# A change to a kernel

A Trainium2 kernel in Tile. Each change is traced through the code before it is run; then its result is given, and at the end why.

## The inputs

From the reference program:

~~~python
D_MODEL = 1024
BATCH = 1
SEQ = 1024
DEPTH = 1
D_MIX = 2 * D_MODEL
ATTN_WIDTH = D_MIX // 2
SB_HEAD_DIM = 64
SB_HEADS = ATTN_WIDTH // SB_HEAD_DIM
SB_BLOCK = 128
SSD_WIDTH = D_MIX - ATTN_WIDTH
SSD_HEAD_DIM = 64
SSD_HEADS = SSD_WIDTH // SSD_HEAD_DIM
SSD_GROUPS = 2
SSD_STATE = 128
SSD_CONV_K = 4
SSD_CHUNK = 128
SSD_CONV_CH = SSD_WIDTH + 2 * SSD_GROUPS * SSD_STATE
IN_SPLITS = (ATTN_WIDTH, ATTN_WIDTH, ATTN_WIDTH, SSD_WIDTH, SSD_WIDTH,
             SSD_GROUPS * SSD_STATE, SSD_GROUPS * SSD_STATE, SSD_HEADS)
D_IN = sum(IN_SPLITS)
MEM_LEN = 256
XA_HEADS = 4
XA_HEAD_DIM = D_MODEL // XA_HEADS
D_FF = 2816
EPS = 1e-6
kernel_name = "hybrid_sb_ssd_macaron_layer"
_drawn_inputs = setup_inputs
def setup_inputs(seed: int = 0) -> dict:
    key = jax.random.key(seed)
    ks = iter(jax.random.split(key, 40))
    def w(shape, fan_in):
        return jax.random.normal(next(ks), (DEPTH,) + shape, jnp.float32) * fan_in ** -0.5
    def gain(n):
        return 1.0 + 0.02 * jax.random.normal(next(ks), (DEPTH, n), jnp.float32)
    x = jax.random.normal(next(ks), (BATCH, SEQ, D_MODEL), jnp.float32)
    mem = jax.random.normal(next(ks), (BATCH, MEM_LEN, D_MODEL), jnp.float32)
    dt0 = jnp.exp(jax.random.uniform(next(ks), (DEPTH, SSD_HEADS), jnp.float32,
                                     math.log(1e-3), math.log(1e-1)))
    dt_bias = dt0 + jnp.log(-jnp.expm1(-dt0))
    a_log = jnp.log(jax.random.uniform(next(ks), (DEPTH, SSD_HEADS), jnp.float32, 1.0, 16.0))
    return {
        "x": x, "mem": mem,
        "ffn1_pre_g": gain(D_MODEL),
        "ffn1_w_gu": w((D_MODEL, 2 * D_FF), D_MODEL),
        "ffn1_w_down": w((D_FF, D_MODEL), D_FF),
        "ffn1_post_g": gain(D_MODEL),
        "mix_pre_g": gain(D_MODEL),
        "w_in": w((D_MODEL, D_IN), D_MODEL),
        "conv_w": w((SSD_CONV_K, SSD_CONV_CH), SSD_CONV_K),
        "conv_b": 0.02 * jax.random.normal(next(ks), (DEPTH, SSD_CONV_CH), jnp.float32),
        "dt_bias": dt_bias,
        "a_log": a_log,
        "d_skip": 1.0 + 0.1 * jax.random.normal(next(ks), (DEPTH, SSD_HEADS), jnp.float32),
        "ssd_norm_g": gain(SSD_WIDTH),
        "attn_norm_g": gain(ATTN_WIDTH),
        "w_out": w((D_MIX, D_MODEL), D_MIX),
        "mix_post_g": gain(D_MODEL),
        "xa_pre_g": gain(D_MODEL),
        "mem_g": gain(D_MODEL),
        "xa_wq": w((D_MODEL, D_MODEL), D_MODEL),
        "xa_wkv": w((D_MODEL, 2 * D_MODEL), D_MODEL),
        "xa_wo": w((D_MODEL, D_MODEL), D_MODEL),
        "xa_post_g": gain(D_MODEL),
        "ffn2_pre_g": gain(D_MODEL),
        "ffn2_w_gu": w((D_MODEL, 2 * D_FF), D_MODEL),
        "ffn2_w_down": w((D_FF, D_MODEL), D_FF),
        "ffn2_post_g": gain(D_MODEL),
    }
def setup_inputs(seed=0):
    import zlib
    import numpy as np
    out = dict(_drawn_inputs(seed))
    spreads = {}
    factors = {'ffn1_pre_g': 3.666,
     'ffn1_post_g': 5.249,
     'mix_pre_g': 3.197,
     'conv_b': 3.94,
     'ssd_norm_g': 5.686,
     'attn_norm_g': 5.826,
     'mix_post_g': 4.117,
     'xa_pre_g': 4.922,
     'mem_g': 3.336,
     'xa_post_g': 17.598,
     'ffn2_pre_g': 30.755,
     'ffn2_post_g': 45.034,
     'd_skip': 8.0}
    for name, (base, spread) in spreads.items():
        noise = np.random.default_rng([zlib.crc32(name.encode()), seed]).standard_normal(out[name].shape)
        drawn = base * np.exp(spread * noise) if base else spread * noise
        out[name] = __import__('jax').numpy.asarray(drawn.astype(out[name].dtype))
    for name, factor in factors.items():
        out[name] = (out[name] * factor).astype(out[name].dtype)
    return out
~~~

## The kernel

This version passes the check below. Parts that the changes do not touch are left out, as marked.

~~~python
from contextlib import ExitStack, contextmanager
import numpy as np
import concourse.bacc as bacc
import concourse.bass as bass
import concourse.tile as tile
from concourse import mybir
from concourse.bass_utils import run_bass_kernel_spmd
F32 = mybir.dt.float32
F32R = mybir.dt.float32r
BF16 = mybir.dt.bfloat16
AF = mybir.ActivationFunctionType
ALU = mybir.AluOpType
AX = mybir.AxisListType
PSUM = bass.MemoryType.PSUM
P = 128
S = 1024
H = 512
KT = 8
D_MODEL = 1024
NFF = 22
MEM = 256
# ... lines 22 to 29 left out
PCOL = {}
# ... lines 31 to 36 left out
class Kern:
# ... lines 38 to 40 left out
        self.clock = 0.0
# ... lines 42 to 49 left out
    def t(self, pool, shape, dt, tag, bufs=None):
        kw = {} if bufs is None else {"bufs": bufs}
        return pool.tile(shape, dt, tag=tag, name=self.nm(tag), **kw)
    @contextmanager
    def pools(self, tag, left, right):
        with ExitStack() as st:
            def pool(n, **kw):
                return st.enter_context(
                    self.tc.tile_pool(name=self.nm(tag + n), bufs=1, reuse_waits="tile", **kw)
                )
            yield [pool(n) for n in left] + [pool(n, side="right") for n in right] + [pool("ps", space=PSUM)]
    def par(self, name, i=0, n=1):
        c, _ = PCOL[name]
        return self.params[:, c + i : c + i + n]
# ... lines 64 to 81 left out
    def kp(self, inst):
        if self.inlater:
            self.tc.keep_in_program_order(inst)
    def run_later(self, upto):
        self.inlater = True
        self.later.sort(key=lambda x: x[0])
        while self.later and self.later[0][0] <= upto:
            self.later.pop(0)[1]()
        self.inlater = False
    def mm(self, out, lhsT, rhs, start, stop):
# ... lines 92 to 99 left out
    def tr(self, out, src, ident=None):
        self._pe(self.nc.tensor.transpose(out, src, self.ident if ident is None else ident), 109.0)
    @contextmanager
    def pinned(self, at):
        self.floating = []
        yield
        if self.floating:
            self.pins.append((at, self.floating[0]))
        self.floating = None
    @staticmethod
    def run_all(gen):
        for _ in gen:
            pass
    def merge(self, a, ta, b, tb):
        ca = cb = 0.0
        live = [True, True]
        while live[0] or live[1]:
            i = 0 if live[0] and (not live[1] or ca * tb <= cb * ta) else 1
            t0 = self.clock
            try:
                next((a, b)[i])
            except StopIteration:
                live[i] = False
            d = self.clock - t0
            if i == 0:
# ... lines 125 to 136 stand in the diff
        lo = self.t(self.wp, [P, KT, P], F32R, "wlo", bufs=3)
        self.split(hi, lo, raw)
        return hi, lo
    def wstream(self, srcs, ahead=1):
# ... lines 141 to 146 left out
    def split(self, hi, lo, src, eng=None):
# ... lines 148 to 151 left out
    def mm3(self, ps, pairs, first=True, last=True):
        n = len(pairs)
        for i, (wh, wl, xh, xl) in enumerate(pairs):
            self.mm(ps, wh, xh, first and i == 0, False)
            self.mm(ps, wh, xl, False, False)
            self.mm(ps, wl, xh, False, last and i == n - 1)
    def proj(self, w, hh):
        wh, wl = w
        ps = self.t(self.mmp, [P, H], F32, "mm")
# ... lines 161 to 166 left out
    def kvproj(self, w, mh, ml):
        wh, wl = w
        ps = self.t(self.mmp, [P, H], F32, "mm")[:, 0:MEM]
# ... lines 170 to 184 left out
    def rms_cols(self, groups, c, ones=None, r2=None):
        nc = self.nc
        ps = self.t(self.msp, [P, H], F32, "ms", bufs=1)
        nb = 0
        for g, accs in enumerate(groups):
            w = ones[g] if isinstance(ones, list) else self.ones if ones is None else ones
            for b in range(accs[0].shape[1] // P):
                for i, acc in enumerate(accs):
                    self.mm(
                        ps[:, nb : nb + 1], acc[:, b * P : (b + 1) * P], w, i == 0, i == len(accs) - 1
                    )
                nb += 1
        if r2 is not None:
            self.kp(nc.vector.tensor_tensor(out=c, in0=ps[:, 0:nb], in1=r2, op=ALU.mult))
            self.kp(nc.vector.tensor_tensor(out=c, in0=c, in1=r2, op=ALU.mult))
            self.kp(nc.scalar.activation(c, c, AF.Sqrt, bias=self.eps))
        else:
            self.kp(nc.scalar.activation(c, ps[:, 0:nb], AF.Sqrt, bias=self.eps))
        self.kp(nc.vector.reciprocal(c, c))
        if r2 is not None:
            self.kp(nc.vector.tensor_tensor(out=c, in0=c, in1=r2, op=ALU.mult))
    def rms_rows(self, c, r):
        nc = self.nc
        pool, tag = self.msp, "ms"
        nb = c.shape[1]
        dg = self.t(self.tp, [P, 4, P], F32, "dg", bufs=1)
        self.kp(
            nc.vector.tensor_tensor(
                out=dg[:, 0:nb, :], in0=self.ident[:, :].unsqueeze(1).to_broadcast([P, nb, P]),
                in1=c.unsqueeze(2).to_broadcast([P, nb, P]), op=ALU.mult,
            )
        )
# ... lines 217 to 222 stand in the diff
            self.kp(nc.scalar.square(accs[i], src))
        else:
            sq = self.t(self.tp, [P, H], F32, f"sq{i % 2}")[:, 0 : src.shape[-1]]
# ... lines 226 to 264 stand in the diff
        accs2 = []
        def presum(d):
            if d == 0:
                accs2.extend(self.new_accs())
            self.sumsq(accs2, d, self.F[hh][d])
        T0 = self.clock
        if step is None:
            with self.pinned(T0 + 2500):
                cols()
            with self.pinned(T0 + 6000):
# ... lines 275 to 286 stand in the diff
            q.append((t, lambda d=d: apply(d)))
            if out is None:
# ... lines 289 to 297 stand in the diff
        self.run_later(float("inf"))
        self.R[hh], self.C[hh] = self.next_norm
    def pre(self, hh, accs, t1, t2):
        c = self.t(self.rp, [P, 4], F32, f"cpre{hh}", bufs=2)
        r = self.t(self.rp, [P, H], F32, f"rpre{hh}", bufs=1)
        with self.pinned(t1):
            self.rms_cols([accs], c)
# ... lines 305 to 347 stand in the diff
                t = self.t(sp, [P, H], F32, "ft", bufs=2)
                nc.vector.tensor_tensor(out=t, in0=ps, in1=self.R[hh], op=ALU.mult)
                nc.scalar.activation(t, t, AF.Silu)
                return t
            def up(t, ps):
                nc.vector.tensor_tensor(out=t, in0=t, in1=ps, op=ALU.mult)
# ... lines 354 to 370 left out
            W = [(wgu[i], g) for i in idx]
            act = {}
            if begin is None:
                W = self.wstream(W)
                nxt = {}
                for hh in range(2):
                    one(0, hh, act)
                    one(1, hh, act)
# ... lines 379 to 389 stand in the diff
                    act[(0, hh)] = up(t, self.proj_now(w[1], hh))
                    ts.append(gate(self.proj_now(w[2], hh), hh))
                W = self.wstream(W[3:])
                w = next(W)
                for hh in range(2):
                    act[(1, hh)] = up(ts[hh], self.proj_now(w, hh))
            for b in range(1, NB - 1):
# ... lines 397 to 399 left out
                else:
                    both(0, act)
                    self.down([(wdn[b - 1], prev)], [0, 1], b == 1)
                both(1, act)
            prev = act
            act = {}
            one(0, 0, act)
            one(1, 0, act)
            last = [(wdn[NB - 2], prev), (wdn[NB - 1], act)]
# ... lines 409 to 429 stand in the diff
        with self.pools("ss", ["a"], ["b"]) as (ep, sp, pp):
            def evac(ps, u, hh):
                nc.vector.tensor_tensor(out=u[:, hh * H : (hh + 1) * H], in0=ps, in1=self.R[hh], op=ALU.mult)
            def conv(u, ti, out):
                nc.scalar.activation(
                    out, u, AF.Identity, scale=self.par("conv_w", 4 * ti + 3), bias=self.par("conv_b", ti)
# ... lines 436 to 457 left out
            def dt_weights():
                raw = self.t(ep, [P, KT, 16], F32, "dtraw")
# ... lines 460 to 594 left out
            def chunk(qd, c, St, ed, xdt, M, CE, xdec):
                xs, Bl = env["x", qd], env["g", qd // 2][2]
                cs = slice(c * P, (c + 1) * P)
# ... lines 598 to 638 left out
            ready, yacc = [], []
# ... lines 640 to 647 left out
            def gate(qd):
                xs, zs = env["x", qd], env["z", qd]
                silu(zs)
                for hh in range(2):
                    hsl = slice(hh * H, (hh + 1) * H)
                    for i in range(2):
                        o = zs[i][:, hsl]
                        nc.gpsimd.tensor_tensor(out=o, in0=o, in1=xs[i][:, hsl], op=ALU.mult)
                        nc.sync.dma_start(out=self.mix_d[8 + 2 * qd + i][:, hsl], in_=o)
                        if qd % 2 == 0 and i == 0:
                            nc.scalar.square(yacc[hh], o)
                        else:
                            sq = self.t(self.tp, [P, H], F32, f"sq{i}")
                            nc.scalar.square(sq, o)
                            nc.vector.tensor_tensor(out=yacc[hh], in0=yacc[hh], in1=sq, op=ALU.add)
            def group_norm(gr):
                c = self.norm_c[gr] = self.t(self.rp, [P, 8], F32, f"cy{gr}")
                self.rms_cols([[y] for y in yacc], c, ones=self.ones512)
            def mem_prep():
                mh = [self.t(sp, [P, 4, MEM], F32R, "xs", bufs=4) for _ in range(2)]
                ml = [self.t(ep, [P, 4, MEM], F32R, "u", bufs=2) for _ in range(2)]
                keep = self.t(sp, [P, S], F32, "Ct", bufs=2)
                acc, rm = keep[:, 0:MEM], keep[:, MEM : 2 * MEM]
                for q in range(2):
                    raw = self.t(self.wp, [P, 4, MEM], F32, "wraw", bufs=2)
                    nc.sync.dma_start(out=raw, in_=ap["memT"][:, 4 * q : 4 * q + 4, :])
                    for i in range(4):
                        if q == 0 and i == 0:
                            nc.scalar.square(acc, raw[:, 0, :])
                        else:
                            sq = self.t(self.tp, [P, H], F32, f"sq{i % 2}")[:, 0:MEM]
# ... lines 679 to 682 left out
            def keys(n0, n1):
                mh, ml, acc, rm = env["mem"]
                if n0 == 0:
                    self.mem_c = self.t(self.rp, [P, 2], F32, "cmem")
                    self.rms_cols([[acc]], self.mem_c)
                    yield
                for n in range(n0, n1):
                    ps = yield from self.kvproj(next(W), mh, ml)
                    if n == 0:
                        self.rms_rows(self.mem_c[:, :], rm)
                    t = self.t(self.tp, [P, H], F32, "sq0")[:, 0:MEM]
                    nc.vector.tensor_tensor(out=t, in0=ps, in1=rm, op=ALU.mult)
                    i = n % 2
                    if i == 0:
                        env["ko"] = self.t(sp, [P, 4, MEM], F32R, "Bt")
# ... lines 698 to 707 stand in the diff
                [(ap["w_ssd"][i], g) for i in range(24)] + [(ap["w_kv"][i], gm) for i in range(8)]
            )
            def fill_some(gen, n):
                for _ in range(n):
                    next(gen)
                    yield
            def inproj():
                for kind, n in (
                    ("x", 1), ("z", 0), ("bc", 1), ("x", 2), ("z", 1), ("x", 3), ("z", 2), ("z", 3)
                ):
# ... lines 718 to 721 left out
                    elif kind == "x":
                        for i in range(2):
                            out.append((yield from conv_tile(next(W), 2 * n + i, "xs", 4)))
                        silu(out)
                    else:
                        out.append((yield from conv_tile(next(W), 9, "Bt", 1)))
                        out.append((yield from conv_tile(next(W), 11, "Ct", 2)))
                        silu(out)
                    env[kind, n] = out
                    if (kind, n) == ("z", 2):
                        env["mem"] = mem_prep()
                yield from keys(0, 5)
            us = [self.t(ep, [P, S], F32, "u", bufs=2) for _ in range(2)]
            us.append(self.t(sp, [P, S], F32, "Ct", bufs=2))
            us.append(self.t(sp, [P, S], F32, "xs", bufs=4))
            outs = [
                self.t(sp, [P, S], F32, tag, bufs=n) for tag, n in (("Bt", 1), ("Ct", 2), ("xs", 4), ("xs", 4))
            ]
            dtT = self.t(ep, [P, S], F32, "zs", bufs=3)[0:32, :]
            dtw = dt_weights()
            for i in range(4):
                evac(self.proj_now(next(W), 0), us[i], 0)
# ... lines 744 to 755 left out
            def first():
                env["dt"] = dt_sums(*dt_wide)
                yield
                env["g", 0] = yield from bc(*outs[0:2])
            for _ in range(14):
                next(fill)
            self.merge(first(), 3800, fill_some(fill, 14), 1730 * 14 / 2)
            self.merge(chunks(), 68000, fill, 130000)
            gates()
            self.run_all(keys(5, 8))
            group_norm(1)
    def attention(self):
        nc, ap = self.nc, self.ap
        g = self.par("mix_pre_g", 0, 8)
        with self.pools("at", ["o", "a"], []) as (op, sp, pp):
            turn = [0]
            def tr_tile(shape):
                turn[0] = (turn[0] + 1) % 3
                if turn[0]:
                    return self.t(pp, shape, F32, "tr", bufs=2)
                return self.t(self.msp, shape, F32, "ms", bufs=1)
            oacc = self.t(op, [P, H], F32, "oacc")
            gm = self.par("mem_g", 0, 8)
            W = self.wstream(
# ... lines 780 to 782 left out
            def inproj(p):
                Q = [self.t(sp, [P, S], F32R, "q", bufs=3) for _ in range(2)]
                K = [self.t(sp, [P, S], F32R, "k", bufs=3) for _ in range(2)]
                V = [self.t(sp, [P, 8, P], F32R, "v", bufs=3) for _ in range(2)]
# ... lines 787 to 792 left out
                def vtr(hh, t):
# ... lines 794 to 796 left out
                    src = ps[:, :, :].rearrange("p j (a d) -> p a j d", a=2)
# ... lines 798 to 826 left out
                last = self.proj(wk, 1)
# ... lines 828 to 868 left out
            def finish(p, a, c, av):
                both = self.t(self.tp, [P, H], F32, "sq0")
                tl, o = both[0:64, 0:256], both[0:64, 256:512]
                rows, cols = slice(c // 2 * 64, c // 2 * 64 + 64), slice(c % 2 * 256, c % 2 * 256 + 256)
                acc, sq = oacc[rows, cols], both[rows, 0:256]
                nc.scalar.copy(tl, av[64:128, :])
                nc.vector.tensor_tensor(out=o, in0=av[0:64, :], in1=tl, op=ALU.add)
                csl = slice(c * 256, (c + 1) * 256)
                nc.sync.dma_start(out=self.mix_d[p][a * 64 : a * 64 + 64, csl], in_=o)
                if p == 0 and a == 0:
                    nc.scalar.square(acc, o)
                else:
                    nc.scalar.square(sq, o)
                    nc.gpsimd.tensor_tensor(out=acc, in0=acc, in1=sq, op=ALU.add)
            box = {}
            def transpose(p, a, c, A, jj):
                edge = jj == c
                tr = tr_tile([P, 4, P])
                ath = self.t(sp, [P, 4, P], F32R, "ath", bufs=4)
                atl = self.t(sp, [P, 4, P], F32R, "atl", bufs=4)
                first = 1 if edge else 0
                if edge:
                    for x in (ath, atl):
                        nc.gpsimd.memset(x[:, 0, :].bitcast(F32), 0.0)
                for n in range(first, 4):
                    b = 2 * jj + 1 - n // 2
                    self.tr(tr[:, n, :], A[n % 2][:, b * P : (b + 1) * P])
                self.split(ath[:, first:4, :], atl[:, first:4, :], tr[:, first:4, :])
                def prod():
                    V = heads[p][2][a]
                    if jj == 0:
                        box["av"] = self.t(self.mmp, [P, H], F32, "mm")[:, 0:256]
                    av = box["av"]
                    for j in range(2):
                        x = slice(2 - 2 * j, 4 - 2 * j)
                        for src in (ath, atl):
                            self.mm(
                                av, V[:, 2 * jj + j, :], src[:, x, :].rearrange("p a b -> p (a b)"),
                                jj == 0 and j == 0 and src is ath, edge and j == 1 and src is atl,
                            )
                    if edge:
                        finish(p, a, c, av)
                return prod
# ... lines 912 to 917 left out
            def values(p, a, c, A):
                for jj in range(c + 1):
                    prods.append((p, transpose(p, a, c, A, jj)))
                    yield
                    yield from drain(3)
# ... lines 923 to 929 left out
            def mem_prep():
                m = [self.t(sp, [P, 4, MEM], F32R, t, bufs=n) for t, n in (("q", 3), ("k", 3), ("v", 3), ("ql", 2))]
                for q in range(2):
                    for i in range(2):
                        raw = self.t(sp, [P, 2, MEM], F32, "ev", bufs=2)
# ... lines 935 to 937 left out
            def memory_values(mh, ml):
# ... lines 939 to 941 left out
                for n in range(8):
# ... lines 943 to 946 left out
                    if n > 0:
                        vout(*pend_v.pop(0))
                        yield
                vout(*pend_v.pop(0))
            pend_v = []
            def vout(n, t):
                pt = tr_tile([P, 2, P])
                for m in range(2):
                    self.tr(pt[:, m, :], t[:, m * P : (m + 1) * P])
# ... lines 956 to 965 stand in the diff
                yield from drain(0)
            self.run_all(inproj(0))
            for p in range(7):
                self.merge(units(p), 24000, inproj(p + 1), 32500)
            mem, last = mem_prep(), tail()
            while not pend or pend[0][0] < 7 or any(p < 7 for p, _ in prods):
                next(last)
            self.merge(last, 22000, memory_values(*mem), 18000)
# ... lines 974 to 976 left out
    def mix_out(self):
        nc, ap = self.nc, self.ap
        with self.pools("mo", ["r", "a"], ["f"]) as (rp, sp, fp0, dnp):
# ... lines 980 to 983 left out
            W = self.wstream(
# ... lines 985 to 987 left out
            def load(kt, hh):
                raw = self.t(sp, [P, H], F32, "oraw", bufs=4)
                nc.sync.dma_start(out=raw, in_=self.mix_d[kt][:, hh * H : (hh + 1) * H])
                hi = self.t(sp, [P, H], F32R, "ohi", bufs=10)
                lo = self.t(sp, [P, H], F32R, "olo", bufs=10)
                self.split(hi, lo, raw)
                return hi, lo
# ... lines 995 to 1009 left out
            for n, (hh, part) in enumerate(passes):
# ... lines 1011 to 1013 left out
                for d0 in range(0, 8, 2):
                    ws = [next(W), next(W)]
                    ps = {}
                    for kk in range(2):
                        for j in range(2):
                            if kk == 0 or part:
                                ps[j] = self.t(dnp, [P, H], F32, "dn", bufs=4)
                            for k in range(4 * kk, 4 * kk + 4):
                                wh, wl = ws[j]
# ... lines 1023 to 1028 left out
                            F = self.F[hh][d0 + j]
                            if part and kk == 0:
                                nc.vector.tensor_tensor(out=F, in0=ps[j], in1=R[0], op=ALU.mult)
                            else:
                                t = self.t(self.tp, [P, H], F32, "sq0")
                                nc.vector.tensor_tensor(out=t, in0=ps[j], in1=R[1 if part else 2], op=ALU.mult)
                                nc.gpsimd.tensor_tensor(out=F, in0=F, in1=t, op=ALU.add)
                    prefetch(n + 1, d0)
                    prefetch(n + 1, d0 + 1)
                if n == 1:
# ... lines 1039 to 1049 stand in the diff
        with self.pools("xf", ["a", "b"], []) as (sp, sp2, pp):
            wq = [(ap["w_q"][i], g) for i in range(8)]
# ... lines 1052 to 1061 stand in the diff
                q[s] = []
                for i in range(2):
                    ps = yield from self.proj(next(W), hh)
                    hi = self.t(sp, [P, H], F32R, "qh", bufs=4)
                    lo = self.t(sp, [P, H], F32R, "ql", bufs=4)
                    self.split(hi, lo, ps)
                    q[s].append((hi, lo))
            def scores(s):
# ... lines 1070 to 1076 left out
                for tb in range(4):
# ... lines 1078 to 1080 left out
                    st = self.t(sp, [P, 2], F32, "st", bufs=4)
# ... lines 1082 to 1090 left out
            def values(s):
                VH, VL = V[s]
                pT = [[self.t(sp, [P, H], F32R, f"pt{n}{m}", bufs=1) for m in range(2)] for n in range(2)]
                for tp in range(2):
                    tr = self.t(pp, [P, 2, 256], F32, "tr", bufs=1)
# ... lines 1096 to 1120 left out
            def out_part(ps, w, hh, k0, k1):
                for k in range(k0, k1):
                    self.mm3(ps, [(w[0][:, k, :], w[1][:, k, :], *o[hh][k])], k == 0, k == 7)
                    yield
            def out_parts(k0, k1, n=2):
                for i in range(n):
                    yield from out_part(ps[i], ws[i], 1, k0, k1)
            def out_copy(ps, hh):
                F = self.t(self.fp, [P, H], F32, f"F1{len(self.F[hh])}")
# ... lines 1130 to 1136 stand in the diff
            for s in range(8):
                hh = s // 4
                if s == 2:
                    self.resid(0, 4000)
                if s == 4:
                    self.F[0] = []
# ... lines 1143 to 1154 left out
                if s < 7:
                    step = zip_(values(s), scores(s + 1))
                    if s < 6:
                        fill = qproj(s + 2)
                        for _ in range(2):
                            next(fill)
                        self.merge(step, 6100, fill, 8300)
                    else:
                        self.F[1] = []
# ... lines 1164 to 1170 stand in the diff
            next(v)
            self.run_all(out_part(ps[1], ws[1], 1, 4, 6))
            self.run_all(v)
            for d in range(8):
                if d < 2:
                    self.run_all(out_part(ps[d], ws[d], 1, 6, 8))
# ... lines 1177 to 1183 left out
    def run(self):
        nc, tc, ap = self.nc, self.tc, self.ap
        with tc.tile_pool(name="const", bufs=1) as cp, tc.tile_pool(name="state", bufs=1, reuse_waits="tile") as xp, \
                tc.tile_pool(name="rp", bufs=1) as rp, tc.tile_pool(name="tp", bufs=1) as tp, \
                tc.tile_pool(name="wp", bufs=1, reuse_waits="tile") as wp, \
                tc.tile_pool(name="mmp", bufs=3, space=PSUM) as mmp, \
                tc.tile_pool(name="msp", bufs=1, space=PSUM) as msp:
# ... lines 1191 to 1213 left out
            def consts():
                cst = self.t(self.fp, [P, 3, P], F32, "rpost")
                nc.sync.dma_start(out=cst, in_=ap["consts"])
                nc.scalar.copy(self.ident, cst[:, 0, :])
                nc.scalar.copy(self.tri, cst[:, 1, :])
# ... lines 1219 to 1245 stand in the diff
            self.ssd()
            self.attention()
            with tc.tile_pool(name="f", bufs=1, reuse_waits="tile", side="right") as self.fp:
                self.mix_out()
                self.xattn()
            self.ffn(ap["w_gu2"], ap["w_dn2"], "ffn2_pre_g", "ffn2_post_g", ap["out"])
# ... lines 1252 to 1256 left out
    return np.ascontiguousarray(np.stack([ident, tri, mask], axis=1))
def _select():
# ... lines 1259 to 1262 left out
    cols = [c.astype(np.float32) for c in cols]
    cols[3], cols[4] = -cols[3], -cols[4]
    return np.stack(cols + [(i % 4 == h).astype(np.float32) for h in range(4)], axis=1)
def _tiles(w, cols):
    k = w.shape[0]
    r = w.reshape(k // P, P, w.shape[1])
# ... lines 1269 to 1275 stand in the diff
    a = {n: np.asarray(v) for n, v in inp.items()}
    x = a["x"][0].T.reshape(KT, P, S)
    m = a["mem"][0].T.reshape(KT, P, MEM).transpose(1, 0, 2)
    par = []
    for n, w in PARAMS:
# ... lines 1281 to 1287 left out
        elif n in ("dt_bias", "a_log"):
            par.append(np.tile(v[None, :], (P, 1)))
# ... lines 1290 to 1293 left out
    zc, xc, bc, cc = 3072, 4096, 5120, 5376
# ... lines 1295 to 1298 left out
    return {
# ... lines 1300 to 1302 left out
        "consts": _consts(),
        "w_gu1": _tiles(a["ffn1_w_gu"][0], gu_cols),
        "w_dn1": _dtiles(a["ffn1_w_down"][0]),
        "w_ssd": _tiles(w_in, ssd),
        "w_dt": np.ascontiguousarray(w_in[:, 5632:].reshape(KT, P, 16).transpose(1, 0, 2)),
        "w_qkv": _tiles(w_in, qkv),
        "w_out": np.concatenate([_tiles(a["w_out"][0][i : i + 1024], [d * P for d in range(8)]) for i in (0, 1024)]),
# ... lines 1310 to 1315 stand in the diff
def build(arrays):
    nc = bacc.Bacc("TRN2", target_bir_lowering=False, num_devices=1)
    ap = {
# ... lines 1319 to 1325 stand in the diff
def kernel(**inputs):
# ... lines 1327 to 1331 stand in the diff
~~~

## The check

Each version is built for the chip and then run in the instruction-level simulator with its race detector on. The run must end, and the outputs must be finite and agree with the reference within bounds. A version can fail by a data race, a semaphore race, a deadlock, NaN or inf, wrong values, a read of memory that it has not written, or a refusal by the build. The simulator fills memory that was never written with NaN and refuses most reads of bytes that still belong to an earlier tile. Tile gives a tile its slot at its first write; tiles of one tag take their slots in the order in which the code first writes them, while other ready work may be reordered; a deadlock over slots is found when the kernel is built. The race detector takes semaphore waits and drains, with what follows from them, as order. Queue order serves between TensorE's matmuls and transposes, except in the row-tile case below; on another engine it does not order a compute instruction's write after an earlier compute instruction's read, whatever the distance. It also counts as data races, when nothing orders them, two engines on one PSUM bank and 32-partition quadrant, reads included; two matmuls from different row tiles of one tiling mode into one bank and quadrant; and two Pool instructions in which different Q7 cores both read or both write the same 16 partitions, the cores being counted from each operand's start partition. A wait on an engine's compute instruction covers its earlier compute instructions. Most reads of SBUF or PSUM bytes last written under another tensor's name are refused, padding included.

## Change 1, to the kernel above

~~~diff
--- before.py
+++ after.py
@@ -125,12 +125,12 @@
                 ca += d
             else:
                 cb += d
-    def wtile(self, src, gain):
+    def wtile(self, src, gain, eng=None):
         nc = self.nc
         raw = self.t(self.wp, [P, KT, P], F32, "wraw", bufs=2)
         nc.sync.dma_start(out=raw, in_=src)
         if gain is not None:
-            nc.gpsimd.tensor_tensor(
+            (eng or nc.gpsimd).tensor_tensor(
                 out=raw, in0=raw, in1=gain.unsqueeze(2).to_broadcast([P, KT, P]), op=ALU.mult
             )
         hi = self.t(self.wp, [P, KT, P], F32R, "whi", bufs=3)
@@ -217,6 +217,7 @@
         ps = self.t(pool, [P, H], F32, tag, bufs=1)
         self.mm(ps[:, 0 : nb * P], self.one, dg[:, 0:nb, :].rearrange("p a b -> p (a b)"), True, True)
         self.kp(nc.scalar.copy(r, ps[:, 0 : nb * P]))
+        return ps[:, 0 : nb * P]
     def sumsq(self, accs, i, src):
         nc = self.nc
         if i < 2:
@@ -226,39 +227,40 @@
             self.kp(nc.scalar.square(sq, src))
             eng = nc.gpsimd if i % 2 else nc.vector
             self.kp(eng.tensor_tensor(out=accs[i % 2], in0=accs[i % 2], in1=sq, op=ALU.add))
+        if i == KT - 1:
+            self.kp(nc.vector.tensor_tensor(out=accs[0], in0=accs[0], in1=accs.pop(), op=ALU.add))
     def new_accs(self, n=H):
         return [self.t(self.fp, [P, H], F32, f"acc{i}")[:, 0:n] for i in range(2)]
     def xl(self, hh, dt):
         return self.t(self.xp, [P, H], dt, f"xl{hh}", bufs=KT + 1)
-    def resid(self, hh, step, start=0):
+    def resid(self, hh, step, start=0, eng=None):
+        eng = eng or self.nc.gpsimd
         def one(d):
             XH, XL = self.XH[hh][d].bitcast(F32), self.XL[hh][d].bitcast(F32)
             self.XL[hh][d] = self.xl(hh, F32)
-            self.kp(self.nc.gpsimd.tensor_tensor(out=self.XL[hh][d], in0=XH, in1=XL, op=ALU.add))
+            self.kp(eng.tensor_tensor(out=self.XL[hh][d], in0=XH, in1=XL, op=ALU.add))
         self.later += [(self.clock + start + step * d, lambda d=d: one(d)) for d in range(KT)]
-    def post(self, hh, gname, r2, out=None, step=None, cs=slice(0, H)):
+    def post(self, hh, gname, r2, out=None, step=None, spread=True):
         nc = self.nc
-        n = cs.stop - cs.start
-        nb = n // P
-        accs = self.new_accs(n)
+        accs = self.new_accs()
         for d in range(KT):
-            self.sumsq(accs, d, self.F[hh][d][:, cs])
-        c = self.t(self.tp, [P, 4], F32, "cpost", bufs=2)[:, 0:nb]
-        r = self.t(self.fp, [P, H], F32, "rpost", bufs=1)[:, 0:n]
+            self.sumsq(accs, d, self.F[hh][d])
+        c = self.t(self.tp, [P, 4], F32, "cpost", bufs=2)
+        r = self.t(self.fp, [P, H], F32, "rpost", bufs=1)
         def cols():
-            self.rms_cols([accs], c, r2=None if r2 is None else r2[:, cs.start // P : cs.stop // P])
+            self.rms_cols([accs], c, r2=r2)
         def rows():
             self.rms_rows(c, r)
         def apply(d):
-            F = self.F[hh][d][:, cs]
+            F = self.F[hh][d]
             self.kp(
                 nc.vector.scalar_tensor_tensor(
                     out=F, in0=F, scalar=self.par(gname, d), in1=r, op0=ALU.mult, op1=ALU.mult
                 )
             )
-            self.kp(nc.vector.tensor_tensor(out=F, in0=F, in1=self.XL[hh][d][:, cs], op=ALU.add))
+            self.kp(nc.vector.tensor_tensor(out=F, in0=F, in1=self.XL[hh][d], op=ALU.add))
             if out is not None:
-                nc.sync.dma_start(out=out[d, :, hh * H + cs.start : hh * H + cs.stop], in_=F)
+                nc.sync.dma_start(out=out[d], in_=F)
                 return
             self.XL[hh][d] = self.xl(hh, F32R)
             self.split(self.XH[hh][d], self.XL[hh][d], F, nc.gpsimd if d % 2 == 0 else nc.vector)
@@ -275,12 +277,11 @@
                 rows()
             for d in range(KT):
                 apply(d)
-            if out is None:
-                for d in range(KT):
-                    presum(d)
-                self.pre(hh, accs2, T0 + 23000, T0 + 28000)
+            for d in range(KT):
+                presum(d)
+            self.pre(hh, accs2, T0 + 23000, T0 + 28000)
             return
-        t1, t2, t3 = (6000, 11000, 14000) if step > 2500 else (4500, 9000, 11000)
+        t1, t2, t3 = (7000, 12000, 15000) if step > 2500 else (5500, 10000, 12000)
         q = [(t1, cols), (t2, rows)]
         for d in range(KT):
             t = t3 + step * d
@@ -289,9 +290,10 @@
                 q.append((t + 800, lambda d=d: presum(d)))
         if out is None:
             c2 = self.t(self.rp, [P, 4], F32, f"cpre{hh}", bufs=2)
-            r2_ = self.t(self.rp, [P, H], F32, f"rpre{hh}", bufs=1)
+            r2_ = self.t(self.rp, [P, H], F32, f"rpre{hh}", bufs=1) if spread else None
             q.append((t + t1 + 4000, lambda: self.rms_cols([accs2], c2)))
-            q.append((t + t2 + 4000, lambda: self.rms_rows(c2[:, :], r2_)))
+            if spread:
+                q.append((t + t2 + 4000, lambda: self.rms_rows(c2[:, :], r2_)))
             self.next_norm = (r2_, c2)
         self.later += [(T0 + t, f) for t, f in q]
     def flush(self, hh):
@@ -305,43 +307,118 @@
         with self.pinned(t2):
             self.rms_rows(c[:, :], r)
         self.R[hh], self.C[hh] = r, c
-    def dtile(self, src):
-        raw = self.t(self.dp, [P, 2, 256], F32, "draw", bufs=2)
+    def dtile(self, src, tag=None):
+        raw = self.t(self.dp, [P, H], F32, "draw", bufs=2)
         self.nc.sync.dma_start(out=raw, in_=src)
-        wh = self.t(self.dp, [P, 2, 256], F32R, "dhi", bufs=self.db)
-        wl = self.t(self.dp, [P, 2, 256], F32R, "dlo", bufs=self.db)
+        if tag is None:
+            wh = self.t(self.dp, [P, H], F32R, "dhi", bufs=4)
+            wl = self.t(self.dp, [P, H], F32R, "dlo", bufs=4)
+        else:
+            w = self.t(self.wp, [P, 2, H], F32R, tag, bufs=3)
+            wh, wl = w[:, 0], w[:, 1]
         self.split(wh, wl, raw)
         return wh, wl
-    def down(self, blocks, halves, first, cs=slice(0, H)):
+    def down(self, blocks, halves, first):
+        for dh in range(2):
+            ws = [self.dtile(src[dh, k]) for src, _ in blocks for k in range(2)]
+            for hh in halves:
+                ps = [self.t(self.dnp, [P, H], F32, "dn", bufs=4) for _ in range(4)]
+                for j, w in enumerate(ws):
+                    for i in range(4):
+                        self.down_mm(ps[i], w, blocks[j // 2][1][(j % 2, hh)], i, hh, j == 0, j == len(ws) - 1)
+                        if j == len(ws) - 1:
+                            self.down_sum(self.F[hh][self.fi(dh, i, hh)], ps[i], first)
+    def fi(self, dh, i, hh):
+        return 2 * i + dh if self.rows and hh else 4 * dh + i
+    def down_mm(self, ps, w, x, i, hh, start, stop):
+        c = slice(i * P, i * P + P)
+        (wh, wl), (xh, xl) = w, x
+        if self.rows and hh:
+            wh, wl, xh, xl = xh[:, c], xl[:, c], wh, wl
+        else:
+            wh, wl = wh[:, c], wl[:, c]
+        self.mm3(ps, [(wh, wl, xh, xl)], start, stop)
+    def down_sum(self, F, ps, first):
+        if first:
+            self.nc.vector.tensor_copy(F, ps)
+        else:
+            self.nc.vector.tensor_tensor(out=F, in0=F, in1=ps, op=ALU.add)
+    def last_rows(self, blocks, out):
         nc = self.nc
-        n = cs.stop - cs.start
-        for q in range(4):
-            ws = [self.dtile(src[q]) for src, _ in blocks]
-            out = [
-                (2 * q + dd, hh, slice(dd * P, (dd + 1) * P), self.t(self.dnp, [P, H], F32, "dn", bufs=4)[:, 0:n])
-                for dd in range(2) for hh in halves
-            ]
-            ks = [(i, k) for i in range(len(blocks)) for k in range(2)]
-            for j, (i, k) in enumerate(ks):
-                for d, hh, c, ps in out:
-                    xh, xl = blocks[i][1][(k, hh)]
-                    self.mm3(
-                        ps, [(ws[i][0][:, k, c], ws[i][1][:, k, c], xh[:, cs], xl[:, cs])], j == 0, j == len(ks) - 1
-                    )
-                    if j < len(ks) - 1:
-                        continue
-                    F = self.F[hh][d][:, cs]
-                    if first:
-                        nc.vector.tensor_copy(F, ps)
-                    else:
-                        nc.vector.tensor_tensor(out=F, in0=F, in1=ps, op=ALU.add)
+        grow = self.grow
+        r2 = self.C[1]
+        rh = self.t(self.ep, [P, 4], F32, "rh")
+        nc.vector.tensor_scalar(out=rh, in0=r2, scalar1=0.5, scalar2=None, op0=ALU.mult)
+        ws = [
+            [self.dtile(src[dh, k], (None, ("whi", "wlo")[n])[dh]) for n, (src, _) in enumerate(blocks) for k in range(2)]
+            for dh in range(2)
+        ]
+        def shift(tb):
+            xt = [self.t(self.mmp, [P, H], F32, "mm") for _ in range(2)]
+            for d in range(KT):
+                self.tr(xt[d // 4][:, (d % 4) * P : (d % 4 + 1) * P], self.XL[1][d][:, tb * P : (tb + 1) * P])
+            return xt
+        def product(tb, c, ps, j):
+            dh = c.start // H
+            w = [x[:, c.start % H : c.start % H + ps.shape[1]] for x in ws[dh][j]]
+            self.down_mm(ps, w, blocks[j // 2][1][(j % 2, 1)], tb, 1, j == 0, j == 3)
+        def ssq(tb, c, ps):
+            F = F_(tb, c)
+            self.down_sum(F, ps, False)
+            sq = self.t(self.tp, [P, H], F32, f"sq{c.start // H}")[:, 0 : ps.shape[1]]
+            st = self.t(self.ep, [P, 1], F32, "st", bufs=4)
+            nc.scalar.activation(sq, F, AF.Square, scale=r2[:, tb : tb + 1], accum_out=st)
+            if sums[tb] is not None:
+                nc.vector.tensor_tensor(out=st, in0=st, in1=sums[tb], op=ALU.add)
+            sums[tb] = st
+        def gain(tb, c):
+            F = F_(tb, c)
+            (nc.vector if c.start else nc.gpsimd).scalar_tensor_tensor(
+                out=F, in0=F, scalar=rh[:, tb : tb + 1], in1=grow[:, c], op0=ALU.mult, op1=ALU.mult
+            )
+        def root(tb):
+            c = sums[tb]
+            nc.scalar.activation(c, c, AF.Sqrt, scale=1.0 / D_MODEL, bias=self.eps)
+        def finish(tb, xt, width):
+            nc.vector.reciprocal(sums[tb], sums[tb])
+            for c0 in range(0, D_MODEL, width):
+                F = F_(tb, slice(c0, c0 + width))
+                nc.vector.scalar_tensor_tensor(
+                    out=F, in0=F, scalar=sums[tb], in1=xt[c0 // H][:, c0 % H : c0 % H + width], op0=ALU.mult, op1=ALU.add
+                )
+                nc.sync.dma_start(out=out[tb, :, c0 : c0 + width], in_=F)
+        def F_(tb, c):
+            return self.F[1][2 * tb + c.start // H][:, c.start % H : c.start % H + c.stop - c.start]
+        sums = [None] * 4
+        halves = [slice(0, H), slice(H, 2 * H)]
+        for tb in range(4):
+            parts = halves if tb < 3 else [halves[0], slice(H, H + 256), slice(H + 256, 2 * H)]
+            ps = {c.start: self.t(self.dnp, [P, H], F32, "dn", bufs=4)[:, 0 : c.stop - c.start] for c in parts}
+            if tb == 0:
+                for c in parts:
+                    for j in range(3):
+                        product(tb, c, ps[c.start], j)
+            for c in parts:
+                for j in range(3 if tb == 0 else 0, 4):
+                    product(tb, c, ps[c.start], j)
+                ssq(tb, c, ps[c.start])
+                if c is parts[-1]:
+                    root(tb)
+                gain(tb, c)
+                if tb and c is parts[0]:
+                    self.run_later(float("inf"))
+                    finish(tb - 1, shift(tb - 1), H)
+        finish(3, shift(3), 256)
     def new_F(self):
         self.F = [[self.t(self.fp, [P, H], F32, f"F{hh}{d}") for d in range(KT)] for hh in range(2)]
     def ffn(self, wgu, wdn, gpre, gpost, out=None, begin=None):
-        nc = self.nc
+        nc, ap = self.nc, self.ap
         with self.pools("ff", ["a"], ["f"]) as (sp, fp, dnp):
-            self.fp, self.dp, self.db, self.dnp = fp, fp, 4, dnp
+            self.fp, self.dp, self.ep, self.dnp, self.rows = fp, fp, sp, dnp, out is not None
             self.new_F()
+            if out is not None:
+                self.grow = self.t(sp, [P, D_MODEL], F32, "grow")
+                nc.sync.dma_start(out=self.grow, in_=ap["g_row"])
             g = self.par(gpre, 0, 8)
             NB = NFF // 2
             def gate(ps, hh):
@@ -379,11 +456,12 @@
                     one(0, hh, nxt)
                     self.down([(wdn[0], act)], [hh], True)
             else:
-                w = [self.wtile(*W[0])]
+                w = [self.wtile(*W[0], nc.vector)]
                 begin(0)
-                w.append(self.wtile(*W[1]))
+                w.append(self.wtile(*W[1], None))
                 begin(1)
-                w.append(self.wtile(*W[2]))
+                w.append(self.wtile(*W[2], None))
+                begin(2)
                 ts = []
                 for hh in range(2):
                     t = gate(self.proj_now(w[0], hh), hh)
@@ -409,21 +487,18 @@
             self.resid(0, 2000)
             self.down(last, [0], False)
             self.run_later(float("inf"))
-            self.post(0, gpost, self.C[0], out, step=1800)
+            self.post(0, gpost, self.C[0], out and out[0], step=1800)
             one(0, 1, act)
             one(1, 1, act)
-            self.resid(1, 2000, 6000)
             if out is None:
+                self.resid(1, 2000, 6000)
                 self.down(last, [1], False)
                 c1 = self.C[1]
                 self.flush(0)
                 self.post(1, gpost, c1)
             else:
-                for c in range(2):
-                    cs = slice(c * 256, c * 256 + 256)
-                    self.down(last, [1], False, cs)
-                    self.run_later(float("inf"))
-                    self.post(1, gpost, self.C[1], out, cs=cs, step=None if c else 600)
+                self.resid(1, 1, 0, nc.vector)
+                self.last_rows(last, out[1].rearrange("(t p) d -> t p d", p=P))
     def ssd(self):
         nc, ap = self.nc, self.ap
         g = self.par("mix_pre_g", 0, 8)
@@ -662,7 +737,8 @@
                             nc.vector.tensor_tensor(out=yacc[hh], in0=yacc[hh], in1=sq, op=ALU.add)
             def group_norm(gr):
                 c = self.norm_c[gr] = self.t(self.rp, [P, 8], F32, f"cy{gr}")
-                self.rms_cols([[y] for y in yacc], c, ones=self.ones512)
+                with self.pinned(self.clock + 0):
+                    self.rms_cols([[y] for y in yacc], c, ones=self.ones512)
             def mem_prep():
                 mh = [self.t(sp, [P, 4, MEM], F32R, "xs", bufs=4) for _ in range(2)]
                 ml = [self.t(ep, [P, 4, MEM], F32R, "u", bufs=2) for _ in range(2)]
@@ -698,10 +774,7 @@
                     o = env["ko"]
                     self.split(o[:, i, :], o[:, 2 + i, :], t)
                     if i == 1:
-                        for j in range(2):
-                            nc.sync.dma_start(
-                                out=self.kv_d[n // 2][j].bitcast(F32), in_=o[:, 2 * j : 2 * j + 2, :].bitcast(F32)
-                            )
+                        nc.sync.dma_start(out=self.kv_d[n // 2][0].bitcast(F32), in_=o.bitcast(F32))
             env = {}
             gm = self.par("mem_g", 0, 8)
             W = self.wstream(
@@ -956,10 +1029,7 @@
                 o = self.t(op, [P, 4, P], F32R, "vo", bufs=2)
                 self.split(o[:, 0:2, :], o[:, 2:4, :], pt)
                 cc = slice((n % 2) * P, (n % 2) * P + P)
-                for j in range(2):
-                    nc.sync.dma_start(
-                        out=self.kv_d[n // 2][2 + j].bitcast(F32)[:, :, cc], in_=o[:, 2 * j : 2 * j + 2, :].bitcast(F32)
-                    )
+                nc.sync.dma_start(out=self.kv_d[n // 2][1].bitcast(F32)[:, :, cc], in_=o.bitcast(F32))
             def tail():
                 yield from units(7)
                 yield from values(*pend.pop())
@@ -1039,11 +1109,11 @@
                     R = {0: norm_row(0, 1, 500), 1: norm_row(1, 1, 1500)}
                 if n == 1:
                     self.run_later(float("inf"))
-                    self.post(0, "mix_post_g", None, step=5000)
+                    self.post(0, "mix_post_g", None, step=5000, spread=False)
                     self.resid(1, 6000)
                 if n == 3:
                     self.flush(0)
-                    self.post(1, "mix_post_g", None, step=3000)
+                    self.post(1, "mix_post_g", None, step=3000, spread=False)
     def xattn(self):
         nc, ap = self.nc, self.ap
         g = self.par("xa_pre_g", 0, 8)
@@ -1052,10 +1122,10 @@
             wo = [(ap["w_o"][i], None) for i in range(8)]
             W = self.wstream(wq + wq[0:4] + wo + wq[4:8] + wo)
             K, V, q, p, o = {}, {}, {}, {}, {0: [], 1: []}
-            def load(d, s, tag, bufs, n0):
-                d[s] = [self.t(sp, [P, 2, MEM], F32R, f"{tag}{n}", bufs=bufs) for n in range(2)]
-                for n in range(2):
-                    nc.gpsimd.dma_start(out=d[s][n], in_=self.kv_d[s % 4][n0 + n])
+            def load(d, s, tag, bufs, n):
+                t = self.t(sp, [P, 4, MEM], F32R, tag, bufs=bufs)
+                nc.gpsimd.dma_start(out=t, in_=self.kv_d[s % 4][n])
+                d[s] = t[:, 0:2, :], t[:, 2:4, :]
             scale = []
             def qproj(s):
                 hh = s // 4
@@ -1130,7 +1200,7 @@
                 nc.scalar.copy(F, ps)
                 self.F[hh].append(F)
             load(K, 0, "k", 2, 0)
-            load(V, 0, "v", 1, 2)
+            load(V, 0, "v", 1, 1)
             self.run_all(qproj(0))
             load(K, 1, "k", 2, 0)
             self.merge(scores(0), 2600, qproj(1), 8300)
@@ -1164,7 +1234,7 @@
                         ws = [next(W) for _ in range(2)]
                         ps = [self.t(self.mmp, [P, H], F32, "mm") for _ in range(2)]
                         self.merge(step, 6100, out_parts(0, 4), 5200)
-                    load(V, s + 1, "v", 1, 2)
+                    load(V, s + 1, "v", 1, 1)
             v = values(7)
             self.run_all(out_part(ps[0], ws[0], 1, 4, 6))
             next(v)
@@ -1219,27 +1289,28 @@
                 nc.vector.tensor_copy(self.side, self.par("sel", 5).to_broadcast([P, P]))
                 nc.scalar.copy(self.identb, cst[:, 0, :])
                 nc.scalar.copy(self.maskb, cst[:, 2, :])
-                for n in ("ffn1_post_g", "ffn2_post_g"):
-                    g = self.par(n, 0, 8)
+                for g in (self.par(n, 0, 8) for n in ("ffn1_post_g", "ffn2_post_g")):
                     nc.vector.tensor_scalar(out=g, in0=g, scalar1=0.5, scalar2=None, op0=ALU.mult)
             def load_x(hh):
-                accs = self.new_accs()
                 for d in range(KT):
                     x = self.F[hh][d]
                     nc.sync.dma_start(out=x, in_=ap["xT"][d, :, hh * H : (hh + 1) * H])
                     self.split(self.XH[hh][d], self.XL[hh][d], x)
-                    self.sumsq(accs, d, x)
-                return accs
+            def norm_x(hh, t1, t2):
+                accs = self.new_accs()
+                for d in range(KT):
+                    self.sumsq(accs, d, self.F[hh][d])
+                self.pre(hh, accs, t1, t2)
             def begin(step):
                 if step == 0:
-                    self.acc0 = load_x(0)
+                    load_x(0)
+                elif step == 1:
+                    consts()
+                    norm_x(0, 8500, 13500)
                 else:
-                    consts()
-                    self.pre(0, self.acc0, 4000, 8000)
-                    self.pre(1, load_x(1), 24000, 28000)
-            self.kv_d = [
-                [tc.dram_tile([P, 2, MEM], F32R, name=f"kv{h}{n}") for n in range(4)] for h in range(4)
-            ]
+                    load_x(1)
+                    norm_x(1, 24000, 28000)
+            self.kv_d = [[tc.dram_tile([P, 4, MEM], F32R, name=f"kv{h}{n}") for n in range(2)] for h in range(4)]
             self.norm_c = {}
             self.mix_d = [tc.dram_tile([P, S], F32, name=f"mix{i}") for i in range(16)]
             self.ffn(ap["w_gu1"], ap["w_dn1"], "ffn1_pre_g", "ffn1_post_g", begin=begin)
@@ -1269,7 +1340,7 @@
     return np.ascontiguousarray(np.stack([r[:, :, c : c + P].transpose(1, 0, 2) for c in cols]))
 def _dtiles(w):
     k = w.shape[0]
-    return np.ascontiguousarray(w.reshape(k // 256, 2, P, 4, 256).transpose(0, 3, 2, 1, 4))
+    return np.ascontiguousarray(w.reshape(k // 256, 2, P, 2, H).transpose(0, 3, 1, 2, 4))
 def _cols(v):
     return v.reshape(-1, P).T
 def _layout(inp):
@@ -1310,6 +1381,7 @@
         "w_q": _tiles(a["xa_wq"][0], [i * P for i in range(8)]),
         "w_kv": _tiles(a["xa_wkv"][0], [i * P for i in range(16)]),
         "w_o": _tiles(a["xa_wo"][0], [d * P for d in range(8)]),
+        "g_row": np.ascontiguousarray(np.broadcast_to(a["ffn2_post_g"][0], (P, D_MODEL))),
         "w_gu2": _tiles(a["ffn2_w_gu"][0], gu_cols),
         "w_dn2": _dtiles(a["ffn2_w_down"][0]),
     }
@@ -1319,7 +1391,9 @@
         n: nc.dram_tensor(f"in_{n}", v.shape, mybir.dt.from_np(v.dtype), kind="ExternalInput").ap()
         for n, v in arrays.items()
     }
-    ap["out"] = nc.dram_tensor("out_h", (KT, P, S), F32, kind="ExternalOutput").ap()
+    ap["out"] = [
+        nc.dram_tensor(n, v, F32, kind="ExternalOutput").ap() for n, v in (("out_a", (KT, P, H)), ("out_b", (H, D_MODEL)))
+    ]
     with tile.TileContext(nc) as tc:
         Kern(nc, tc, ap).run()
     return nc
@@ -1327,5 +1401,5 @@
     arrays = _layout(inputs)
     nc = build(arrays)
     r = run_bass_kernel_spmd(nc, [{f"in_{n}": v for n, v in arrays.items()}], core_ids=[0])
-    out = np.asarray(r.results[0]["out_h"]).reshape(D_MODEL, S)
-    return np.ascontiguousarray(out.T).reshape(1, S, D_MODEL)
+    first, second = (np.asarray(r.results[0][n]) for n in ("out_a", "out_b"))
+    return np.concatenate([first.reshape(D_MODEL, H).T, second]).reshape(1, S, D_MODEL)
~~~

### Trace

1. The hunks in order.
 - `wtile` gains `eng`; tags wraw/whi/wlo are unchanged.
 - `rms_rows` returns its "ms" slice.
 - `sumsq` folds accs[1] into accs[0] at i == 7 and pops it.
 - `resid` takes an engine. `post` loses `cs`, gains `spread`, and writes `out[d]`.
 - `dtile`/`down` move to [P,512] tiles and halves dh. `fi`, `down_mm`, `down_sum` and `last_rows` are new. `ffn` adds "grow".
 - The start-up order of wtile and begin changes.
 - `group_norm` is pinned.
 - kv_d becomes two DRAM tiles of [P,4,MEM] per head, with loads under tags "k" and "v".
 - mix_out posts use spread=False. load_x is split from norm_x.
 - `_dtiles`, g_row, two outputs and the host concat change.

2. Does the pop break a sum? At i=7 the acc1 update runs on Pool. Then `tensor_tensor(out=accs[0], in0=accs[0], in1=accs.pop())` evaluates left to right, so accs[0] is acc0 and the pop yields acc1. The list then has one entry, and rms_cols runs one matmul per column with i == 0 and i == len-1, so start and stop are both true. In `post`, `cols` reads the list after the eight eager sumsq calls. accs2 gets its presum(7) at t+800, while rms_cols runs at t+t1+4000, later in the sorted list. The closure sees the full sum.

3. Start-up. Could a pinned norm deadlock? The order is wtile W0, load_x(0), wtile W1, consts, norm_x(0), wtile W2, load_x(1), norm_x(1). The identity is written by consts before rms_rows(0). acc0 for hh=1 reuses the single slot once rms_cols(0) has read it. A projection is 24 matmuls of 512 columns, about 5.2 µs, so the pins at 8500 and 13500 fall in the second and third projections of hh=0. These need only w[1], w[2] and XH/XL of half 0. The fourth projection needs an "mm" slot of three, freed by gate, which needs R[0]. That pin lies before the end of the third projection at about 15.6 µs. Half 1 keeps 24000/28000, inside the fifth and sixth. No cycle appears. The Vector gain multiply of W0 reads the same params as before, SBUF only.

4. `_dtiles`: reshape (n,2,P,2,512), transpose (0,3,1,2,4), giving (n,dh,k,P,512). `src[dh,k]` is [P,512], matching "draw". For half 0, column block i of dh is d = 4*dh+i, which is `fi`. For half 1 with rows, lhsT is act[:, c], 128 tokens, and rhs is the weight, 512 columns. The output is token block i by 512 features, stored in F[1][2*i+dh]. `F_(tb,c)` returns 2*tb + c.start//512. For c = 768:1024 this is index 2*tb+1, columns 256:512. The swapped mm3 gives act_hi·w_hi, act_hi·w_lo and act_lo·w_hi, the same three products. Layouts agree.

5. Slots in `down`. Two blocks need four dtiles per dh; dhi/dlo have four. "dn" has four banks and one group of four per half. The next dh's splits come after the matmuls that release the slots. In `last_rows`, dh=0 takes four dhi/dlo. dh=1 takes two tiles of whi and two of wlo, of three each, [P,2,512] F32R = 4096 bytes, equal to [P,8,128]. Earlier projection weights were all consumed before, after `one(1, 1, act)`. That drains.

6. PSUM in `last_rows`: mmp 3 + ms 1 + dn 4 = 8 banks. tb=0 opens two groups (j 0..2 for both parts, then j=3), each in its own bank, so no start flag clears the other's bits. tb=3 has three parts in three banks. `shift` takes two mm banks and puts four fp32 transposes side by side in each. Clearing bits leaves data, per the Trainium skill's PSUM page, and nothing accumulates. `finish` reads one PSUM input, xt, on Vector.

7. Is XL[1] the residual sum when `shift` reads it? `resid(1, 1, 0, nc.vector)` queues eight adds. The first run_later(inf) comes at tb=1, parts[0], directly before `finish(0, shift(0))`. By then all eight have run, and self.XL[1][d] is the F32 tile. New tile 0 takes the ninth slot; tile 1 reuses old XL[0], read last by its own add and by the finished projections. By the same call post(0)'s rest has run too. F[0] and out_a are separate from F[1] and out_b.

8. The arithmetic. ssq sums (r2·F)² over each part; root gives sqrt(sum/1024 + eps); reciprocal follows. gain multiplies F by 0.5·r2·g, with g_row raw and 0.5 in rh; the params copy is halved separately and used only for half 0. finish gives F·rinv + x. This equals the old formula per token. accum_out fills st afresh, and the partial is added for later parts; root comes after the last add. For tb=3 the parts sum to 1024 columns.

9. "st" has four slots. At tb=1 part 0, sums[0] and the new st are live; finish(0) releases the former. At tb=3 at most sums[2] plus two partials are live. "grow" is written by DMA before gain reads it, in ffn2 only. The growth is about 4 KiB in the ffn2 pool; the whole total cannot be formed from the printed lines.

10. Engine legality. gain on `nc.gpsimd` is scalar_tensor_tensor with F, rh and grow all in SBUF, so the PSUM ban is not met. The Trainium skill does not say whether Pool takes this op. In `gain`, Pool and Vector work on different F tiles. Square with a [P,1] scale is within what ScalarE takes.

11. kv_d: ko holds hi in 0:2 and lo in 2:4; the load splits the same way. V writes columns cc 0:128 and 128:256 over n even and odd, all four rows. The readers use indices 0 and 1, as created. Both halves are written before the load.

12. spread=False leaves R None during xattn. Printed qproj and out_copy use no R; the hidden score lines cannot be checked. ffn2's R comes from the xattn posts with the default spread=True. The group_norm pin is at the current clock, and its inputs yacc come from earlier gates.

13. Output: out_a (8,128,512) reshapes to 1024×512 and is transposed; out_b is 512×1024 with rows tb*128+p. Every out_b column is stored, in two steps of 512 or four of 256. The concat gives 1024×1024.

14. Forecast: no fault follows from the printed lines. The riskiest new access is `shift` reading XL[1], closed by `self.run_later(float("inf"))` just before it. Residual doubt lies with the Pool scalar_tensor_tensor, the space and the hidden use of R. A pass is expected.

Verdict before the run: it passes the check (chance of passing: 80 in 100).

### Result

The version was refused by the build.

~~~text
ValueError: I-23353: Engine Pool is invalid for TensorScalarPtr instruction. Must be DVE. A scalar_tensor_tensor runs only on the Vector engine (DVE), and the compiler refuses the program. Use nc.vector.scalar_tensor_tensor
  line 1322, in run: self.ffn(ap["w_gu2"], ap["w_dn2"], "ffn2_pre_g", "ffn2_post_g", ap["out"])
  line 501, in ffn: self.last_rows(last, out[1].rearrange("(t p) d -> t p d", p=P))
  line 407, in last_rows: gain(tb, c)
  line 376, in gain: (nc.vector if c.start else nc.gpsimd).scalar_tensor_tensor(
~~~

## Trying a fix

The build refuses a `scalar_tensor_tensor` on Pool: only the Vector engine takes it. The listing ends in `gain`, called from `last_rows`, where `(nc.vector if c.start else nc.gpsimd)` picks Pool whenever `c.start` is 0. The first call has tb=0 and the part `halves[0]`, which starts at 0, so it picks Pool; each later block would do so once too. Change 1 added this line. Steps 10 and 14 of the trace doubted the op on Pool but still let it stand. The repair issues the same product F * rh * grow from Vector for every part. Splitting it into two operations legal on Pool would add an instruction and a rounding. The other printed calls, in `apply` and `finish`, already use `nc.vector`.

~~~diff
--- before.py
+++ after.py
@@ -374,5 +374,5 @@
         def gain(tb, c):
             F = F_(tb, c)
-            (nc.vector if c.start else nc.gpsimd).scalar_tensor_tensor(
+            nc.vector.scalar_tensor_tensor(
                 out=F, in0=F, scalar=rh[:, tb : tb + 1], in1=grow[:, c], op0=ALU.mult, op1=ALU.mult
             )
~~~

Every `gain` now issues on Vector with F, rh and grow in SBUF, the form that `apply` already uses, so this refusal cannot recur. No tile, slot or value changes; Tile still orders each gain after the Square that reads F and before `finish`. The remaining risk is a second fault hidden behind the first: the SBUF total with "grow", or the order of slots and pins, which the build had not yet judged. A pass is likely. Chance of passing: 82 in 100.

The patched version passed the check.

The patched version passed, so the refusal is gone and the space, slots and pins that the forecast feared held; it was not run on a chip. The patch cures the fault and gives up the Pool share of `gain`. In the paragraph before the patch, "and a rounding" is unsupported: the fused form also does two multiplies, `op0` and `op1`, and nothing printed shows that it rounds once.

## Why change 1 failed

An engine must accept the opcode itself; operands that it can reach, here all in SBUF, do not make the instruction legal. The build's message supplies that rule for this opcode. Before the change `gain` did not exist, and the printed fused call, in `post`'s `apply`, was on `nc.vector`.

On a chip. The build refuses this version, so no program exists and nothing reaches a chip.

The trace in hindsight. Step 10 went wrong. It found the line, left open whether Pool takes the op and moved on, having tested only the PSUM ban. Operand memory was treated as enough for legality. Step 14 kept this as "Residual doubt" and still forecast a pass. The printed code gave a warning: `apply` and `finish` issue `scalar_tensor_tensor` on `nc.vector`, while the printed Pool arithmetic is `tensor_tensor`. The new line was the only printed Pool use of the fused form. That contrast was a warning, not the rule, which the message supplies.

Step 12 states as fact that the posts in `xattn` use the default `spread`, but those calls are not printed. The run of the patched version showed no second fault.

To carry over. When a change puts an instruction on another engine, including through a conditional engine choice, check that this engine accepts that exact opcode, apart from its operand memories: `scalar_tensor_tensor` is for the Vector engine only.
